# A change to a kernel

A Trainium2 kernel in raw Bass. Each change is traced through the code before it is run; then its result is given, and at the end why.

## The inputs

From the reference program:

~~~python
D_MODEL = 1024
BATCH = 1
SEQ = 256
DEPTH = 2
DEC_BATCH = 8
DEC_SEQ = 1
PAST_LEN = 2048
PAGE_SIZE = 128
N_EVEN = (DEPTH + 1) // 2
N_ODD = DEPTH // 2
MIX_A = D_MODEL // 2
MIX_B = D_MODEL - MIX_A
HG_HEAD_DIM = 128
HG_HEADS = MIX_A // HG_HEAD_DIM
GDN_HEAD_DIM = 128
GDN_HEADS = MIX_B // GDN_HEAD_DIM
GDN_CONV = 4
POOL_WINDOWS = (2, 4, 8, 16)
POOL_GROUPS = len(POOL_WINDOWS)
POOL_GROUP_DIM = D_MODEL // POOL_GROUPS
POOL_BUF = max(POOL_WINDOWS) - 1
D_FF = ((8 * D_MODEL // 3 + 127) // 128) * 128
IN_EVEN = 4 * MIX_A + 4 * MIX_B + 2 * GDN_HEADS
HG_CHUNK = 32
GDN_CHUNK = 64
EPS = 1e-6
kernel_name = 'hybrid_hgrn2_gdn_pool_decoder_step'
~~~

The reference program's inputs, by name, type and shape:

~~~text
x_prompt: float32 [1, 256, 1024]
x_sample: float32 [8, 1, 1024]
state_hgrn: float32 [1, 8, 4, 128, 128]
state_gdn: float32 [1, 8, 4, 128, 128]
state_gdn_conv: float32 [1, 8, 3, 1536]
state_pool: float32 [1, 8, 15, 1024]
hgrn_lb: float32 [1, 512]
w_in_even: float32 [1, 1024, 4104]
hgrn_norm_w: float32 [1, 128]
gdn_conv_w: float32 [1, 4, 1536]
gdn_a_log: float32 [1, 4]
gdn_dt_bias: float32 [1, 4]
gdn_norm_w: float32 [1, 128]
w_out_even: float32 [1, 1024, 1024]
pool_w_in: float32 [1, 1024, 1024]
pool_w_group: float32 [1, 4, 256, 256]
pool_scale: float32 [1, 1024]
norm_ffn1: float32 [2, 1024]
ffn1_w_gate: float32 [2, 1024, 2816]
ffn1_w_up: float32 [2, 1024, 2816]
ffn1_w_down: float32 [2, 2816, 1024]
norm_mix: float32 [2, 1024]
norm_ffn2: float32 [2, 1024]
ffn2_w_gate: float32 [2, 1024, 2816]
ffn2_w_up: float32 [2, 1024, 2816]
ffn2_w_down: float32 [2, 2816, 1024]
final_norm: float32 [1024]
~~~

## The kernel

This version passes the check below. Parts that the changes do not touch are left out, as marked.

~~~python
from contextlib import ExitStack
import numpy as np
import concourse.bass as bass
from concourse import mybir
F32 = mybir.dt.float32
F32R = mybir.dt.float32r
BF16 = mybir.dt.bfloat16
U16 = mybir.dt.uint16
ALU = mybir.AluOpType
ACT = mybir.ActivationFunctionType
P = 128
EPS = 1e-6
PROMPT, NSAMP = 256, 8
TOK = PROMPT + NSAMP
CH = PROMPT // P
D, DFF = 1024, 2816
KD, KF = D // P, DFF // P
BLK = 256
NB = DFF // BLK
HEADS, DH = 4, 128
MIX = D // 2
CONV = 4
CT = 3 * MIX // P
WINDOWS = (2, 4, 8, 16)
PBUF = max(WINDOWS) - 1
PAD = PBUF + 1
LEVELS = 7
SLOT = 1024
WARM, HOLD = 13, 8
RAW, SPL = 4, 4
LEAD = SPL - 1
READ = {1: 4, 2: 5, 4: 6, 5: 7}
GROUPS = (3, 2, 1, 0)
ORDER5 = (6, 7, 4, 5, 2, 3, 0, 1)
SUMB = (7, 5, 7, 7, 0, 2, 0)
POOLED = (8, 7, 8, 8, 7, 8, 7)
FFN_SLOTS = NB * 4 + KF
PROJ = [10, 11, 8, 9, 12, 13, 2, 3, 0, 1, 4, 5, 6, 7, 14, 15]
WO = [(0, 0), (1, 0), (0, 1), (1, 1), (2, 0), (2, 1), (3, 0), (3, 1)]
S_FFN = [0, FFN_SLOTS + 40, 2 * FFN_SLOTS + 40, 3 * FFN_SLOTS + 48]
S_PROJ = FFN_SLOTS
S_WOUT = S_PROJ + 32
S_PIN = 3 * FFN_SLOTS + 40
TOTAL = 4 * FFN_SLOTS + 48
assert S_PIN + 8 == S_FFN[3] and S_FFN[3] + FFN_SLOTS == TOTAL
C_NORM, C_SCALE, C_CONV, C_HGN, C_GDN, NPAR = 0, 56, 64, 112, 113, 114
def build(nc, A, O_):
# ... lines 48 to 51 left out
    FFN_W = [(f1g[0], f1u[0], f1d[0]), (f2g[0], f2u[0], f2d[0]),
             (f1g[1], f1u[1], f1d[1]), (f2g[1], f2u[1], f2d[1])]
    FFN_NORM = [0, 2, 3, 5]
    ctx = ExitStack()
    with ctx:
        def sb(name, shape, dt=F32, on=None):
            return (on or ctx).enter_context(nc.sbuf_tensor(name, shape, dt))
        def sem(name):
            return ctx.enter_context(nc.semaphore(name))
# ... lines 61 to 65 left out
        rstd = sb("rstd", [P, TOK])
        ident = sb("ident", [P, P])
        mean_w = sb("mean_w", [P, P])
        ones = sb("ones", [P, P])
# ... lines 70 to 74 left out
        WAB = sb("WAB", [P, KD, 8])
        SEL = sb("SEL", [P, 4, NSAMP])
# ... lines 77 to 84 left out
        XH = sb("XH", [P, KD * TOK])
        XL = sb("XL", [P, KD * TOK])
        HS1, HS2, TOTS = XL[:, 0:512], XL[:, 512:1024], XL[:, 1024:2048]
        PT = sb("PT", [P, 32, TOK])
        C = sb("C", [P, CT, TOK])
        O = sb("O", [P, KD, TOK])
        DEC = sb("DEC", [P, 8, P])
        AT = sb("AT", [P, 8, P])
# ... lines 93 to 95 left out
        TU = sb("TU", [P, 16, P])
        T = TU[:, 0:8, :]
        U = TU[:, 8:16, :]
        CROW = TU[:, :, :].rearrange("p i n -> p (i n)")[:, 0:CT * P]
        XVK = sb("XVK", [P, 24, P])
        X = XVK[:, 0:8, :]
        VT = XVK[:, 8:16, :]
        KT = XVK[:, 16:24, :]
        VN = sb("VN", [P, 8, P])
        KTf = KT.rearrange("p i n -> p (i n)")
        QK4 = KTf[:, 128:256].rearrange("p (h bh bl m) -> p h bh bl m", h=4, bh=2, bl=4)
        READS = KTf[:, 256:768]
        QE = sb("QE", [P, 4, P])
        S1 = sb("S1", [P, 4, P])
        S2 = sb("S2", [P, 4, P])
        PTf = PT[:, :, :].rearrange("p a b -> p (a b)")
        QP, KS = PTf[:, 16 * TOK:16 * TOK + 1024], PTf[:, 16 * TOK + 1024:16 * TOK + 2048]
        ATT = PTf[:, 16 * TOK + 2048:16 * TOK + 3072].rearrange("p (i n) -> p i n", n=P)
        HVT = PTf[:, 0:1024].rearrange("p (i n) -> p i n", n=P)
        HKT = PTf[:, 1024:2048].rearrange("p (i n) -> p i n", n=P)
        GG = sb("GG", [P, 4, TOK])
        SBUFS = sb("SBUFS", [P, 2, NSAMP, P])
        def SV(j):
            if j in (2, 3):
                return O[:, :, :].rearrange("p a t -> p (a t)")[:, (j - 2) * 1024:(j - 1) * 1024]\
                    .rearrange("p (b n) -> p b n", n=P)
            if j in (4, 5):
                return XH[:, (j - 4) * 1024:(j - 3) * 1024].rearrange("p (b n) -> p b n", n=P)
            return SBUFS[:, j % 2]
        RN = sb("RN", [P, TOK])
# ... lines 126 to 129 left out
        KVH = sb("KVH", [P, 2, 32], F32R)
        KV3 = sb("KV3", [P, 2, 3, 32])
        KM = sb("KM", [96, HEADS, P], F32R)
        VM = sb("VM", [96, NSAMP, P], F32R)
        fold = sb("fold", [96, 32])
        headm = sb("headm", [96, HEADS])
        diagm = sb("diagm", [96, NSAMP])
        WV = sb("WV", [P, 5, 32])
        CB = sb("CB", [P, CT, 24])
        SMALL = sb("SMALL", [P, 384])
        cnt = sb("cnt", [P, 4, 16])
        rinv = sb("rinv", [P, 3])
        GB = XVK[0:8, :, :].rearrange("p i n -> p (i n)")[:, 0:8 * TOK].rearrange("p (a t) -> p a t", a=8)
        ROWS2 = O[:, :, :].rearrange("p a b -> p (a b)")
        PBUFR = SBUFS[:, :, :, :].rearrange("p a b n -> p (a b n)")
        ps = ctx.enter_context(nc.psum_tensor("ps", [P, 8, 512], F32))
# ... lines 146 to 162 left out
        def st(name):
            if name not in stage_sem:
                stage_sem[name] = sem(name)
            return stage_sem[name]
# ... lines 167 to 171 left out
        def group_w(half):
            return (DEC, AT)[half][:, :, :].rearrange("p a b -> p (a b)").rearrange("p (a n) -> p a n", n=256)
        def tile_of(n, z):
            return ORDER5[z] if n == 5 else z
        def parts(n):
            return (x_hi, x_lo) if n == 1 else (xw_hi, xw_lo)
        def sum_bank(n):
            return SUMB[n]
        def v(base, i, per):
            return base if i is None else base + i * per
        def samples_stored(eng, bufs=range(6)):
            for r in bufs:
                eng.wait_ge(st(f"samp_out{r}"), 32 if r < 2 else 16)
        def mixer_space_free(eng):
            eng.wait_ge(st("stored"), 16 * 3)
            eng.wait_ge(st("hs2_out"), 16)
            samples_stored(eng)
        def half_cols(flat, l, side):
            return flat.rearrange("p (j two r) -> p j two r", two=2, r=1 << l)[:, :, side, :]
        @block.sync
        def _(sp):
            def load(s, src, i=None):
                if s >= RAW:
                    sp.wait_ge(lo_done, v(s - RAW + 1, i, 8))
                sp.dma_start(raw[:, s % RAW, :], src).then_inc(raw_in[s % RAW], 16)
            def cols(w, half, c0):
                return w[half * 512:(half + 1) * 512, :].rearrange("(k p) n -> p k n", p=P)[:, :, bass.ds(c0, BLK)]
            def load4(s, src, i=None):
                if s >= RAW:
                    sp.wait_ge(lo_done, v(s - RAW + 1, i, 8))
                sp.dma_start(raw[:, s % RAW, :].rearrange("p (k n) -> p k n", k=4), src)\
                    .then_inc(raw_in[s % RAW], 16)
# ... lines 204 to 233 left out
            for c in range(3):
# ... lines 235 to 237 left out
                else:
                    sp.dma_start(y_sample[:, 0, :], PTf[0:NSAMP, c * D:(c + 1) * D]).then_inc(st("y_out"), 16)
            sp.wait_ge(st("y_out"), 16 * 3)
        def even_scalar(act, tick, link, norm, root):
            A = nc.scalar
            def slots(lo, hi):
                for q in range(lo, hi):
                    tick(S_PROJ + q)
            def tap0(c0):
                act.wait_ge(p_ready, c0 // 2 + 2 if c0 == 8 else (2 if c0 == 4 else 4))
                for c in range(c0, c0 + 4):
                    w = C_CONV + (CONV - 1) * CT + c
                    ins = A.activation(C[:, c, 0:PROMPT], PT[:, 16 + c, 0:PROMPT], ACT.Identity, scale=par[:, w:w + 1])
                ins.then_inc(st("tap0"), 1)
# ... lines 252 to 254 left out
            act.wait_ge(st("conv_hist_T"), 1)
            A.copy(CB[:, :, :], ps[:, 6, 0:CT * 24].rearrange("p (c r) -> p c r", c=CT)).then_inc(st("conv_hist"), 1)
            tap0(4)
            act.wait_ge(st("gate_rows"), 1)
# ... lines 259 to 273 left out
            act.wait_ge(st("tok_T"), 1)
            A.copy(SMALL[:, 0:32], ps[:, 6, 0:32]).then_inc(st("gb_tok"), 1)
            act.wait_ge(st("conv"), 2)
            A.activation(C[:, 8:12, :], C[:, 8:12, :], ACT.Silu).then_inc(st("conv_silu"), 1)
            act.wait_ge(st("gb_rows_mm"), 1)
            A.activation(SMALL[:, 96:128], ps[:, 7, 0:32], ACT.Exp)
            A.copy(SMALL[:, 128:160], ps[:, 7, 32:64]).then_inc(st("bs"), 1)
            act.wait_ge(st("cum_mm"), 2)
            A.activation(QE[:, :, :], psA[:, 4:8, :], ACT.Exp)
# ... lines 283 to 291 left out
            def decay_state(j):
                act.wait_ge(st(f"samp_in{j if j < 6 else j - 6}"), 16 if j < 6 else 32)
                h = j % 4
                for b in range(NSAMP):
                    col = SMALL[:, 96 + 8 * h + b:97 + 8 * h + b] if j < 4 else GG[:, h, PROMPT + b:PROMPT + b + 1]
                    ins = A.activation(SV(j)[:, b, :], SV(j)[:, b, :], ACT.Identity, scale=col)
                ins.then_inc(st("samp_dec"), 1)
            act.wait_ge(st("bs"), 1)
            for j in range(4):
# ... lines 301 to 313 left out
            act.wait_ge(st("tiles_T"), 1)
            A.copy(VT[:, :, :], psB).then_inc(st("tiles_copied"), 1)
            slots(27, 28)
            A.activation(qpv, qa[:, :, 0:PROMPT], ACT.Silu)
            A.activation(SMALL[:, 224:256].rearrange("p (h b) -> p h b", h=4), qa[:, :, PROMPT:TOK],
                         ACT.Silu).then_inc(st("hg_in"), 1)
            slots(28, 30)
            act.wait_ge(st("samp_read"), 1)
            A.copy(READS, ps[:, 6, :]).then_inc(st("read_rows"), 1)
            slots(30, 31)
            act.wait_ge(st("tiles_T"), 3)
            act.wait_ge(st("hg_in"), 1)
            A.copy(HVT, psD).then_inc(st("tiles_copied"), 1)
            act.wait_ge(st("samp_vn"), 1)
            A.copy(KVH[:, 0, :].rearrange("p (h b) -> p h b", h=4), C[:, 4:8, PROMPT:TOK])
            A.copy(KVH[:, 1, :], WV[:, 0, :]).then_inc(st("kv_hi"), 1)
            slots(31, 32)
            gates = [lambda: A.activation(PT[:, 12:16, :], PT[:, 12:16, :], ACT.Sigmoid),
                     lambda: A.activation(PT[:, 28:32, :], PT[:, 28:32, :], ACT.Silu).then_inc(st("gates"), 1)]
            for l in range(1, LEVELS):
                act.wait_ge(st("inv_x"), l)
                if l == 1:
                    act.wait_ge(st("inv"), 1)
                A.copy(half_cols(Xf, l, 0), half_cols(psAf, l, 0)).then_inc(st("inv_xc"), 1)
                if l == 3:
                    act.wait_ge(p_ready, 16)
                    gates[0]()
                if l == 1:
                    act.wait_ge(st("kv3"), 1)
                    A.copy(KVH[:, 0, :], SMALL[:, 192:224])
                    A.copy(KVH[:, 1, :].rearrange("p (h b) -> p h b", h=4), PT[:, 8:12, PROMPT:TOK])\
                        .then_inc(st("kv_hi"), 1)
                if l == LEVELS - 1:
                    gates[1]()
                    act.wait_ge(st("gates"), 1)
                    A.activation(PT[:, 12:16, :], PT[:, 12:16, :], ACT.Identity, scale=par[:, C_HGN:C_HGN + 1])
                    A.activation(PT[:, 28:32, :], PT[:, 28:32, :], ACT.Identity, scale=par[:, C_GDN:C_GDN + 1])\
                        .then_inc(st("gates"), 1)
                if l in READ:
                    decay_state(READ[l])
                if l < LEVELS - 1:
                    act.wait_ge(st("inv_u"), l)
                    A.copy(U[:, :, :], psC).then_inc(st("inv"), 1)
            act.wait_ge(st("tiles_T"), 5)
            A.copy(HKT, psC).then_inc(st("tiles_copied"), 1)
            act.wait_ge(st("hs_mm"), 1)
            A.copy(HS1, ps[:, 2, :]).then_inc(st("hs1"), 1)
            act.wait_ge(st("s1_mm"), 1)
            A.copy(S1[:, :, :], psA[:, 0:4, :]).then_inc(st("s1"), 1)
            act.wait_ge(st("ho_mm"), 1)
            samples_stored(act, (2, 3))
            A.copy(O[:, 0:4, 0:PROMPT], psC.rearrange("p (h c) t -> p h (c t)", h=4)).then_inc(st("o_copied"), 1)
            act.wait_ge(st("o_copied"), 1)
            act.wait_ge(st("so"), 2)
            act.wait_ge(st("norm_ss"), 1)
            A.activation(hn[:, 0:4, :], O[:, 0:4, :], ACT.Square).then_inc(st("norm_sq"), 1)
# ... lines 370 to 372 left out
            act.wait_ge(st("o_mm"), 1)
            A.copy(O[:, 4:8, 0:P], psA[:, 0:4, :])
            A.copy(O[:, 4:8, P:2 * P], psA[:, 4:8, :]).then_inc(st("o_copied"), 1)
            act.wait_ge(st("o_copied"), 2)
            A.activation(hn[:, 4:8, :], O[:, 4:8, :], ACT.Square).then_inc(st("norm_sq"), 1)
# ... lines 378 to 380 left out
            for k in range(KD):
                if k % 4 == 0:
                    act.wait_ge(st("o_norm"), 2 * (k // 4) + 2)
                A.copy(x_hi[:, k, :], O[:, k, :]).then_inc(st("o_hi"), 1)
            for q in range(8):
                tick(S_WOUT + q)
# ... lines 387 to 389 left out
        def odd_scalar(act, tick, norm, root):
            tick(S_PIN)
            root(4)
            for q in range(1, 4):
                tick(S_PIN + q)
            for q in range(4, 8):
                tick(S_PIN + q)
            act.wait_ge(st("prow_T"), 1)
            nc.scalar.copy(C[0:23, 0:4, 0:256], ps[0:23, 0:2, :].rearrange("p b (i n) -> p (b i) n", n=256))\
                .then_inc(st("prow"), 1)
            norm(5)
        @block.scalar
        def _(act):
            chain = [0]
            def link(ins):
                chain[0] += 1
                ins.then_inc(act_chain, 1)
                act.wait_ge(act_chain, chain[0])
            def tick(s, i=None):
                w = s + LEAD
                if w >= TOTAL:
                    return
                if w >= SPL:
                    act.wait_ge(used, v(w - SPL + 1, i, 8))
                act.wait_ge(raw_in[w % RAW], v(16 * (w // RAW + 1), i, 16 * 8 // RAW))
                nc.scalar.copy(w_hi[:, w % SPL, :], raw[:, w % RAW, :]).then_inc(hi_done, 1)
            def square(n, z, d):
                act.wait_ge(x_done, 8 * n + z + 1)
                nc.scalar.activation(hn[:, d, :], x[:, d, :], ACT.Square).then_inc(sq_done, 1)
            def scaled(n, d):
                out = parts(n)[0][:, d, :] if n < 6 else XH[:, d * TOK:(d + 1) * TOK]
                nc.scalar.activation(out, x[:, d, :], ACT.Identity,
                                     scale=par[:, 8 * n + d:8 * n + d + 1]).then_inc(xwhi_done, 1)
            def norm(n, tiles=range(KD)):
                for z in tiles:
                    d = tile_of(n, z)
                    square(n, z, d)
                    scaled(n, d)
            def root(n):
                act.wait_ge(ss_done, n + 1)
                nc.scalar.activation(rstd[:, :], ps[:, sum_bank(n), 0:TOK], ACT.Sqrt, bias=eps[:, 0:1]).then_inc(root_done, 1)
            def ffn(n):
                s0, b0 = S_FFN[n], NB * n
                def silu(b, i=None):
                    act.wait_ge(gate_done, v(b + 1, i, 2))
                    if b:
                        act.wait_ge(prod_done, v(b, i, 2))
                    nc.scalar.activation(sg[:, :, :], pr[:, :, :], ACT.Silu).then_inc(silu_done, 1)
                def round_a(b, i=None):
                    act.wait_ge(prod_done, v(b + 1, i, 2))
                    f = 2 * (b - b0) if i is None else i * 4 + 2 * (b - b0)
                    nc.scalar.copy(a_hi[:, bass.ds(f, 2), :], pr[:, :, :]).then_inc(ahi_done, 1)
                def blk(b, i=None):
                    s = s0 + 4 * (b - b0)
# ... lines 444 to 469 left out
                tick(s1 + KF - 1)
            act.dma_start(PTf[0:NSAMP, 2 * D:3 * D], x_sample[:, 0, :]).then_inc(st("x_in2"), 16)
            for src, r in rows[:4]:
                act.dma_start(prow[8 * r:8 * r + 8, :], src.rearrange("(k p) -> k p", p=P)).then_inc(par_in, 16)
            for z in range(1, KD, 2):
                act.wait_ge(x_T, z + 1)
                nc.scalar.copy(x[:, z, :], ps[:, z, 0:TOK]).then_inc(st("x_odd"), 1)
            act.wait_ge(st("par_T"), 1)
            nc.scalar.copy(par[:, 0:C_CONV], ps[:, 0, TOK:TOK + C_CONV]).then_inc(st("par_ok"), 1)
            act.wait_ge(st("par_ok"), 1)
            act.wait_ge(const_done, 2)
# ... lines 481 to 495 left out
            act.wait_ge(st("par_T"), 2)
            nc.scalar.copy(par[:, C_CONV:NPAR], ps[:, 4, C_CONV:NPAR]).then_inc(st("par_ok"), 1)
            ffn(0)
            even_scalar(act, tick, link, norm, root)
# ... lines 500 to 513 left out
        def even_vector(dve, tick, link, residual, weighted, root_inverse):
            V = nc.vector
            def slots(lo, hi):
                for q in range(lo, hi):
                    tick(S_PROJ + q)
                    if q % 2 == 0 and q > 4:
                        evac(q // 2 - 1)
            def tap(c0, j):
                back = CONV - 1 - j
                for c in range(c0, c0 + 4):
                    w = C_CONV + j * CT + c
                    ins = V.scalar_tensor_tensor(C[:, c, back:PROMPT], PT[:, 16 + c, 0:PROMPT - back],
                                                 par[:, w:w + 1], C[:, c, back:PROMPT], ALU.mult, ALU.add)
                return ins
            def evac(n):
                dve.wait_ge(used, S_PROJ + 2 * n + 2)
                b, z = PROJ[n], 2 * ((n + 1) % 2)
                V.tensor_tensor(PT[:, 2 * b:2 * b + 2, :], ps[:, z:z + 2, 0:TOK], rstd2, ALU.mult)\
                    .then_inc(p_ready, 1)
# ... lines 533 to 545 left out
            link(V.tensor_tensor(GB[:, 7, :], ps[0:8, 7, 0:TOK], rstd[0:8, :], ALU.mult))
            V.tensor_scalar(GB[:, 0, :], GB[:, 7, :], ab8[:, 0:1], None, ALU.add).then_inc(st("gate_rows"), 1)
            dve.wait_ge(st("gate_rows"), 1)
            link(V.tensor_scalar(GB[:, 2, :], GB[:, 0, :], 0.0, None, ALU.max))
# ... lines 550 to 566 left out
            def wall(j):
                return par[:, C_CONV + j * CT:C_CONV + (j + 1) * CT].unsqueeze(2).broadcast_to([P, CT, NSAMP])
# ... lines 569 to 637 left out
            smp = slice(PROMPT, TOK)
            def hb(ap):
                return ap.rearrange("p (h b) -> p h b", h=4)
            vn, kq, tmp2 = WV[:, 0, :], WV[:, 1, :], WV[:, 2, :]
            V.tensor_tensor(hb(kq), C[:, 4:8, smp], C[:, 0:4, smp], ALU.mult).then_inc(st("samp_kq"), 1)
            dve.wait_ge(st("qk_zero"), 1)
            for bh in range(2):
                for y in range(2):
                    ins = V.tensor_copy(QK4[:, :, bh, :, 2 * bh + y],
                                        C[:, 4 * y:4 * y + 4, PROMPT + 4 * bh:PROMPT + 4 * bh + 4])
            ins.then_inc(st("qk4"), 1)
            rd = ps[:, 6, :].rearrange("p (h bl m) -> p h bl m", h=4, bl=4)[:, :, :, 0:4]\
                .rearrange("p h bl (bh y) -> p h bh bl y", bh=2)
            rdq = SMALL[:, 352:384]
            def hbb(ap):
                return ap.rearrange("p h (bh bl) -> p h bh bl", bh=2)
            def kv_parts(y, keys, values):
                dve.wait_ge(st("kv_hi"), y + 1)
                if y:
                    dve.wait_ge(st("kv_T"), 1)
                hi = KVH[:, :, :].bitcast(F32)
                k3, v3 = KV3[:, 0], KV3[:, 1]
                V.tensor_copy(k3[:, 0:2, :], hi[:, 0, :].unsqueeze(1).broadcast_to([P, 2, 32]))
                V.tensor_copy(v3[:, 0:3:2, :], hi[:, 1, :].unsqueeze(1).broadcast_to([P, 2, 32]))
                V.tensor_tensor(hb(k3[:, 2, :]), keys, hb(hi[:, 0, :]), ALU.subtract)
                V.tensor_tensor(hb(v3[:, 1, :]), values, hb(hi[:, 1, :]), ALU.subtract).then_inc(st("kv3"), 1)
            def kv_rows(y):
                dve.wait_ge(st("kv_T"), y + 1)
                if y:
                    dve.wait_ge(st("samp_outer"), 4)
                V.tensor_tensor(KM[:, :, :], ps[0:96, 7, 256:384].unsqueeze(1).broadcast_to([96, HEADS, P]),
                                headm[:, :].unsqueeze(2).broadcast_to([96, HEADS, P]), ALU.mult)
                V.tensor_tensor(VM[:, :, :], ps[0:96, 7, 384:512].unsqueeze(1).broadcast_to([96, NSAMP, P]),
                                diagm[:, :].unsqueeze(2).broadcast_to([96, NSAMP, P]), ALU.mult)\
                    .then_inc(st("kv_rows"), 1)
            idb = ident[:, :].unsqueeze(1).broadcast_to([P, 8, P])
            def mask(m):
                return lvl[:, m, :].bitcast(U16).unsqueeze(1).broadcast_to([P, 8, P])
# ... lines 676 to 684 left out
            V.copy_predicated(T[:, :, :], mask(LEVELS), psA).then_inc(st("inv_tc"), 1)
            dve.wait_ge(st("tok_T"), 1)
            dve.wait_ge(st("gb_rows_mm"), 1)
            V.memset(X[:, :, :], 0.0).then_inc(st("inv"), 1)
            slots(29, 30)
            dve.wait_ge(st("hg_in"), 1)
            link(V.tensor_scalar(SMALL[:, 224:256], SMALL[:, 224:256], DH ** -0.5, None, ALU.mult))
            V.tensor_tensor(WV[:, 3, :], SMALL[:, 192:224], SMALL[:, 224:256], ALU.mult).then_inc(st("samp_kq"), 1)
            V.tensor_scalar(QP, QP, DH ** -0.5, None, ALU.mult).then_inc(st("hg_q"), 1)
            slots(30, 31)
            V.memset(ATT[:, :, :], 0.0).then_inc(st("hg_merge"), 1)
            dve.wait_ge(st("read_T"), 1)
            V.tensor_copy(hbb(hb(rdq)), rd[:, :, :, :, 0])
            link(V.tensor_tensor(hbb(hb(tmp2)), hbb(C[:, 8:12, smp]), rd[:, :, :, :, 1], ALU.subtract))
            V.tensor_tensor(vn, tmp2, SMALL[:, 128:160], ALU.mult).then_inc(st("samp_vn"), 1)
            kv_parts(0, C[:, 4:8, smp], hb(vn))
            slots(31, 32)
            g = GG[:, :, 0:PROMPT]
            tots = []
# ... lines 704 to 726 left out
            def halves(m, l, side):
                return half_cols(lvl[:, m, :].bitcast(U16), l, side).unsqueeze(1)\
                    .broadcast_to([P, 8, P >> (l + 1), 1 << l])
            def merge(tile, m, l, side, flat):
                return V.copy_predicated(
                    tile.rearrange("p i (j two r) -> p i j two r", two=2, r=1 << l)[:, :, :, side, :],
                    halves(m, l, side),
                    flat.rearrange("p (i j two r) -> p i j two r", i=8, two=2, r=1 << l)[:, :, :, side, :])
            def new_state(j):
                dve.wait_ge(st("samp_dec"), j + 1)
                dve.wait_ge(st("samp_outer"), j + 1)
                V.tensor_tensor(SV(j), SV(j), psD, ALU.add).then_inc(st("samp_new"), 1)
            kv_rows(0)
            for r in range(LEVELS + 1):
# ... lines 741 to 755 left out
                    dve.wait_ge(st("inv"), r)
                    merge(U, r, r, 1, psAf).then_inc(st("inv"), 1)
                if r:
                    level_update(r - 1)
                new_state(r)
                if r == 1:
                    kv_parts(1, hb(SMALL[:, 192:224]), PT[:, 8:12, smp])
                if r == 3:
                    kv_rows(1)
            dve.wait_ge(st("tiles_T"), 4)
            V.tensor_tensor(KT[:, :, :], psA, SMALL[:, 80:88].unsqueeze(2).broadcast_to([P, 8, P]), ALU.mult)\
                .then_inc(st("kt"), 1)
            dve.wait_ge(st("vn_mm"), 1)
            V.tensor_tensor(VN[:, 0:4, :], psB[:, 0:4, :], beta[:, 0:4].unsqueeze(2).broadcast_to([P, 4, P]), ALU.mult)\
                .then_inc(st("vn"), 1)
            samples_stored(dve, (2, 3))
            dve.wait_ge(st("samp_kq_mm"), 2)
            dve.wait_ge(st("samp_read"), 5)
            V.tensor_tensor(WV[:, 2, :], ps[:, 7, 128:160], vn, ALU.mult)
            link(V.tensor_tensor(hb(WV[:, 4, :]), hb(ps[:, 7, 160:192]), PT[:, 8:12, smp], ALU.mult))
            V.tensor_tensor(O[:, 4:8, smp], hb(rdq), hb(WV[:, 2, :]), ALU.add).then_inc(st("so"), 1)
            V.tensor_tensor(O[:, 0:4, smp], hb(ps[:, 7, 0:32]), hb(WV[:, 4, :]), ALU.add).then_inc(st("so"), 1)
            totc = tots[-1].rearrange("p (h c) -> p h c", h=4)[:, :, 1:2].broadcast_to([P, 4, P])
            hs1v, hs2v = [a.rearrange("p (h n) -> p h n", h=4) for a in (HS1, HS2)]
            dve.wait_ge(st("hs1"), 1)
            dve.wait_ge(st("hg_lvl"), LEVELS + 1)
            link(V.tensor_tensor(hs2v, hs1v, totc, ALU.mult))
            dve.wait_ge(st("hs_mm"), 2)
            V.tensor_tensor(HS2, HS2, ps[:, 3, :], ALU.add).then_inc(st("hs2"), 1)
            dve.wait_ge(st("s1_mm"), 2)
            dve.wait_ge(st("ebt"), 1)
# ... lines 787 to 813 left out
            dve.wait_ge(st("s2_mm"), 1)
            V.tensor_tensor(S2[:, :, :], S2[:, :, :], psB[:, 4:8, :], ALU.add).then_inc(st("s2"), 1)
            gated(1)
            def out_ended(d):
                return used, S_WOUT + WO.index((d // 2, 1)) + 1
# ... lines 819 to 828 left out
        def odd_vector(dve, tick, link, residual, root_inverse):
            V = nc.vector
            W = PAD + TOK
# ... lines 832 to 875 left out
        def _(dve):
            chain = [0]
            def link(ins):
                chain[0] += 1
                ins.then_inc(dve_chain, 1)
                dve.wait_ge(dve_chain, chain[0])
            def tick(s, i=None):
                w = s + LEAD
                if w >= TOTAL:
                    return
                dve.wait_ge(hi_done, v(w + 1, i, 8))
                nc.vector.tensor_tensor(w_lo[:, w % SPL, :], raw[:, w % RAW, :],
                                        w_hi[:, w % SPL, :].bitcast(F32), ALU.subtract).then_inc(lo_done, 1)
            def residual(scale, ended, n=None, tiles=range(KD)):
                for z in tiles:
                    d = tile_of(n, z)
                    dve.wait_ge(*ended(d))
                    sc = scale if isinstance(scale, float) else scale[:, d:d + 1]
                    nc.vector.scalar_tensor_tensor(x[:, d, :], ps[:, (z + 2) % 8 if n == 5 else d, 0:TOK], sc, x[:, d, :], ALU.mult, ALU.add)\
                        .then_inc(x_done, 1)
                    if n is not None and n < 6 and z > tiles[0]:
                        weighted(n, z - 1)
                if n is not None and n < 6:
                    weighted(n, tiles[-1])
            def weighted(n, z):
                dve.wait_ge(xwhi_done, 8 * n + z + 1)
                d = tile_of(n, z)
                hi, lo = parts(n)
                nc.vector.scalar_tensor_tensor(lo[:, d, :], x[:, d, :], par[:, 8 * n + d:8 * n + d + 1],
                                               hi[:, d, :].bitcast(F32), ALU.mult, ALU.subtract)\
                    .then_inc(xwlo_done, 1)
            def root_inverse(n):
                dve.wait_ge(root_done, n + 1)
                nc.vector.reciprocal(rstd[:, :], rstd[:, :]).then_inc(rstd_done, 1)
                dve.wait_ge(rstd_done, n + 1)
            def ffn(n):
                s0, b0 = S_FFN[n], NB * n
                def gate(b, i=None):
                    dve.wait_ge(used, v(s0 + 4 * (b - b0) + 2, i, 8))
                    if b > b0:
                        dve.wait_ge(alo_done, v(b, i, 2))
                    st4 = 4 * ((b - b0 + (n == 3)) % 2)
                    nc.vector.tensor_tensor(pr[:, :, :], ps[:, st4:st4 + 2, 0:TOK], rstd2, ALU.mult)\
                        .then_inc(gate_done, 1)
                def factor(b, i=None):
                    dve.wait_ge(silu_done, v(b + 1, i, 2))
                    nc.vector.tensor_tensor(sg[:, :, :], sg[:, :, :], rstd2, ALU.mult).then_inc(sg_done, 1)
                def prod(b, i=None):
                    dve.wait_ge(sg_done, v(b + 1, i, 2))
                    dve.wait_ge(used, v(s0 + 4 * (b - b0) + 4, i, 8))
                    st4 = 4 * ((b - b0 + (n == 3)) % 2) + 2
                    nc.vector.tensor_tensor(pr[:, :, :], sg[:, :, :], ps[:, st4:st4 + 2, 0:TOK], ALU.mult)\
                        .then_inc(prod_done, 1)
                def lo_a(b, i=None):
                    dve.wait_ge(ahi_done, v(b + 1, i, 2))
                    f = 2 * (b - b0) if i is None else i * 4 + 2 * (b - b0)
                    nc.vector.tensor_tensor(a_lo[:, bass.ds(f, 2), :], pr[:, :, :],
                                            a_hi[:, bass.ds(f, 2), :].bitcast(F32), ALU.subtract)\
                        .then_inc(alo_done, 1)
# ... lines 935 to 1012 left out
            nc.vector.reciprocal(rinv[:, 0:2], ps[:, 1, 0:2])
            nc.vector.reciprocal(rinv[0:NSAMP, 2:3], ps[0:NSAMP, 1, 2:3]).then_inc(rstd_done, 1)
            dve.wait_ge(rstd_done, 7)
            dve.wait_ge(st("y_T"), 2)
            nc.vector.tensor_scalar(PTf[:, D:2 * D].rearrange("p (a b) -> p a b", a=2), ps[:, 4:6, :], rinv[:, 1:2],
                                    None, ALU.mult).then_inc(st("y_ok1"), 1)
        def even_tensor(pe, mm, three, blk_slot, first_slots, xw_slot):
# ... lines 1020 to 1023 left out
            def slots(lo, hi):
                for q in range(lo, hi):
                    n = q // 2
                    if n >= 2 and q % 2 == 0:
                        pe.wait_ge(p_ready, n - 1)
                    blk_slot(S_PROJ + q, q % 2, 2 * ((n + 1) % 2))
# ... lines 1030 to 1104 left out
            def key_query(y):
                pe.wait_ge(st("samp_kq"), y + 1)
                mm(ps[:, 7, 128 + 32 * y:160 + 32 * y], ones[:, :], WV[:, 1 + 2 * y, :], start=True, stop=True)\
                    .then_inc(st("samp_kq_mm"), 1)
            def kv_rows(y):
                pe.wait_ge(st("kv3"), y + 1)
                if y:
                    pe.wait_ge(st("kv_rows"), 1)
                for z in range(2):
                    ins = tr(ps[0:96, 7, 256 + 128 * z:384 + 128 * z], KV3[:, z].rearrange("p a b -> p (a b)"),
                             ident[:, :])
                ins.then_inc(st("kv_T"), 1)
# ... lines 1117 to 1119 left out
            slots(28, 29)
            pe.wait_ge(st("samp_dec"), 4)
            pe.wait_ge(st("qk4"), 1)
            for h in range(4):
                for bh in range(2):
                    for bl in range(4):
                        ins = mm(ps[32 * bl:32 * bl + 4, 6, h * P:(h + 1) * P], QK4[:, h, bh, bl, :],
                                 SV(h)[:, 4 * bh + bl, :], start=bh == 0, stop=bh == 1)
            ins.then_inc(st("samp_read"), 1)
            slots(29, 30)
            pe.wait_ge(st("read_rows"), 1)
            for h in range(4):
                ins = tr(ps[:, 6, h * P:(h + 1) * P], READS[:, h * P:(h + 1) * P], ident[:, :])
            ins.then_inc(st("read_T"), 1)
            slots(30, 31)
            pe.wait_ge(p_ready, 15)
            for i, (h, c) in enumerate(hc):
                ins = tr(psD[:, i, :], PT[:, 8 + h, c * P:(c + 1) * P], ident[:, :])
            ins.then_inc(st("tiles_T"), 1)
            slots(31, 32)
            kv_rows(0)
            pe.wait_ge(p_ready, 16)
            for r in range(LEVELS + 1):
# ... lines 1143 to 1150 left out
                    pe.wait_ge(st("tiles_copied"), 2)
                else:
                    pe.wait_ge(st("hg_lvl"), r)
                    pe.wait_ge(st("hg_merge"), r + 1)
                    if r >= 2:
                        pe.wait_ge(st("inv"), min(r, LEVELS - 1))
                for i in range(8):
                    ins = mm(psC[:, i, :], KS[:, i * P:(i + 1) * P], QP[:, i * P:(i + 1) * P], start=True, stop=True)
                ins.then_inc(st("hg_att"), 1)
                if inverse:
                    pe.wait_ge(st("inv_xc"), r)
                    pe.wait_ge(st("inv"), r)
                    for i in range(8):
                        l, m = (U, X) if r < LEVELS - 1 else (X, U)
                        ins = mm(psA[:, i, :], l[:, i, :], m[:, i, :], start=True, stop=True)
                    ins.then_inc(st("inv_t" if r < LEVELS - 1 else "inv_u"), 1)
                if r == 2:
                    key_query(1)
                    kv_rows(1)
                pe.wait_ge(st("kv_rows"), r // 4 + 1)
                if r - 1 in READ:
                    j = READ[r - 1]
                    pe.wait_ge(st("samp_dec"), j + 1)
                    for b in range(NSAMP):
                        c = 8 * (j - 4) + b
                        ins = mm(ps[:, 7, c:c + 1], SV(j)[:, b, :], SMALL[:, 224 + c:225 + c], start=True, stop=True)
                    ins.then_inc(st("samp_read"), 1)
                if r:
                    pe.wait_ge(st("samp_new"), r)
                vm = VM[:, :, :].rearrange("p b n -> p (b n)")
                for y in range(2):
                    ins = mm(ps[:, 2 + y, :], KM[:, r % 4, :], vm[:, 512 * y:512 * (y + 1)], start=True, stop=True)
                ins.then_inc(st("samp_outer"), 1)
                if 1 <= r < LEVELS - 1:
                    pe.wait_ge(st("inv_tc"), r + 1)
                    pe.wait_ge(st("hg_merge"), r + 2)
                    for i in range(8):
                        ins = tr(psC[:, i, :], T[:, i, :], ident[:, :])
                    ins.then_inc(st("inv_u"), 1)
            pe.wait_ge(st("inv"), LEVELS)
            for i, (c, h) in enumerate(ch):
                ins = tr(psA[:, i, :], C[:, 4 + h, c * P:(c + 1) * P], ident[:, :])
            ins.then_inc(st("tiles_T"), 1)
            pe.wait_ge(st("hg_lvl"), LEVELS + 1)
            pe.wait_ge(st("hg_merge"), LEVELS + 2)
            for i in range(8):
                ins = tr(psC[:, i, :], KS[:, i * P:(i + 1) * P], ident[:, :])
            ins.then_inc(st("tiles_T"), 1)
            for h in range(4):
                ins = mm(psB[:, h, :], U[:, h, :], VT[:, h, :], start=True, stop=True)
            ins.then_inc(st("vn_mm"), 1)
            pe.wait_ge(st("tiles_copied"), 2)
            pe.wait_ge(st("tiles_copied"), 3)
            pe.wait_ge(st("samp_new"), 8)
            for y in range(2):
                for h in range(4):
                    ins = mm(ps[:, 2 + y, h * P:(h + 1) * P], HKT[:, 2 * h + y, :], HVT[:, 2 * h + y, :], start=True,
                             stop=True)
# ... lines 1209 to 1229 left out
            def mean_squares(y, bank):
                pe.wait_ge(st("norm_sq"), y + 2)
                for d in range(4):
                    ins = mm(ps[0:4, bank, 0:TOK], emean[:, d, 0:4], hn[:, 4 * y + d, :], start=d == 0, stop=d == 3)
                ins.then_inc(st("norm_ss"), 1)
            def factors(y, f):
                pe.wait_ge(st("norm_r"), y + 2)
                for h in range(4):
                    ins = mm(ps[:, 4 * y + h, 0:TOK], ident[:, h:h + 1].broadcast_to([P, P]), f, start=True,
                             stop=True)
                ins.then_inc(st("norm_bc"), 1)
# ... lines 1241 to 1248 left out
            ins.then_inc(st("o_mm"), 1)
            pe.wait_ge(st("so"), 2)
            for h in range(4):
                ins = mm(psB[:, 4 + h, :], KT[:, 4 + h, :], VN[:, 4 + h, :], start=True, stop=True)
# ... lines 1253 to 1270 left out
        def odd_tensor(pe, mm, three, first_slots, xw_slot):
            tr = nc.tensor.transpose
            W = PAD + TOK
# ... lines 1274 to 1305 left out
        def _(pe):
            mm = nc.tensor.matmul
            def three(out, s, c0, hi, lo, first, last):
                wh = w_hi[:, s % SPL, c0:c0 + P]
                wl = w_lo[:, s % SPL, c0:c0 + P]
                mm(out, wh, hi, start=first, stop=False)
                mm(out, wh, lo, start=False, stop=False)
                return mm(out, wl, hi, start=False, stop=last)
            def blk_slot(s, half, banks, i=None, k_wait=None, hi=x_hi, lo=x_lo, order=range(KD)):
                pe.wait_ge(lo_done, v(s + 1, i, 8))
                for k in order[4 * half:4 * half + 4]:
                    if k_wait:
                        pe.wait_ge(*k_wait(k))
                    for j in range(2):
                        ins = three(ps[:, banks + j, 0:TOK], s, k % 4 * BLK + j * P, hi[:, k, :], lo[:, k, :],
                                    k == order[0], k == order[-1])
                ins.then_inc(used, 1)
                return ins
            def xw_slot(s, half, banks, n=None, i=None):
                order = ORDER5 if n == 5 else range(KD)
                blk_slot(s, half, banks, i, n is not None and (lambda k: (xwlo_done, 8 * n + order.index(k) + 1)),
                         *parts(n), order)
            def norm(n):
                alone = POOLED[n] < KD
                if alone:
                    pe.wait_ge(sq_done, 8 * n + KD)
                    mm(ps[:, sum_bank(n), 0:TOK], mean_w[:, :], hn[:, KD - 1, :], start=True, stop=False)
                pe.wait_ge(pooled, n + 1)
                mm(ps[:, sum_bank(n), 0:TOK], mean_w[:, :], hn[:, tile_of(n, 0), :], start=not alone, stop=True)\
                    .then_inc(ss_done, 1)
            def first_slots(s, banks, n):
                pe.wait_ge(x_done, 8 * n + (4 if n == 5 else banks + 2))
                xw_slot(s, 0, banks, n)
                xw_slot(s + 1, 1, banks, n)
                norm(n)
            def opening(banks):
# ... lines 1342 to 1351 left out
                pe.wait_ge(st("conv_par_in"), 16 * 3)
                nc.tensor.transpose(ps[:, 4, 0:NPAR], prow[0:NPAR, :], ident[0:NPAR, 0:NPAR]).then_inc(st("par_T"), 1)
                xw_slot(2, 0, banks + 2)
                xw_slot(3, 1, banks + 2)
# ... lines 1356 to 1384 left out
                def down(f, ds, i=None):
                    hi, lo = (a_hi[:, f, :], a_lo[:, f, :]) if i is None else \
                        [a[:, bass.ds(i * 8 + f, 1), :].rearrange("p a t -> p (a t)") for a in (a_hi, a_lo)]
                    for d in ds:
                        ins = three(ps[:, d, 0:TOK], s1 + f, d * P, hi, lo, f == 0, f == KF - 1)
                    return ins
# ... lines 1391 to 1438 left out
            def back(c, half):
                n = P if c < CH else NSAMP
                for d in range(4 * half, 4 * half + 4):
                    ins = nc.tensor.transpose(ps[0:n, 2 + 2 * c + half, d % 4 * P:(d % 4 + 1) * P],
                                              XH[:, d * TOK + c * P:d * TOK + c * P + n], ident[:, :])
                return ins
# ... lines 1445 to 1461 left out
        def _(pool):
            G = nc.gpsimd
            n_chain = [0]
            def link(ins):
                n_chain[0] += 1
                ins.then_inc(pool_chain, 1)
                pool.wait_ge(pool_chain, n_chain[0])
# ... lines 1469 to 1480 left out
            def sum_squares(n):
                acc = hn[:, tile_of(n, 0), :]
                pool.wait_ge(sq_done, 8 * n + 1)
                for z in range(1, POOLED[n]):
                    pool.wait_ge(sq_done, 8 * n + z + 1)
                    ins = G.tensor_tensor(acc, acc, hn[:, tile_of(n, z), :], ALU.add)
                    if z < POOLED[n] - 1:
                        link(ins)
                ins.then_inc(pooled, 1)
# ... lines 1490 to 1513 left out
            for gi, w in enumerate(WINDOWS):
                link(G.affine_select(out=SEL[:, gi, :], in_=SEL[:, gi, :], compare_op=ALU.is_ge, fill=0.0,
                                     base=-(PBUF - (w - 1)), pattern=[[-PBUF, NSAMP]], channel_multiplier=1))
                ins = G.affine_select(out=SEL[:, gi, :], in_=SEL[:, gi, :], compare_op=ALU.is_ge, fill=0.0,
                                      base=PBUF - 1, pattern=[[PBUF, NSAMP]], channel_multiplier=-1)
            ins.then_inc(st("consts"), 1)
            outs = [0]
            def store(dst, src):
                outs[0] += 16
                pool.dma_start(dst, src).then_inc(st("stored"), 16)
# ... lines 1524 to 1537 left out
            def load_state(j):
                src = (state_gdn if j < 4 else state_hgrn)[0, :, j % 4]
                pool.dma_start(SV(j), src.rearrange("b k v -> k b v")).then_inc(st(f"samp_in{j if j < 6 else j - 6}"), 16)
            load_state(0)
            load_state(1)
            pool.wait_ge(st("conv_hist_T"), 1)
            load_state(2)
            load_state(3)
            G.memset(KTf[:, 128:256], 0.0).then_inc(st("qk_zero"), 1)
            pool.wait_ge(st("crow"), 1)
            pool.dma_start(conv_p[0, 0], CROW[0:3, :]).then_inc(st("conv_rows_out"), 16)
            pool.dma_start(conv_s[0, :, CONV - 2, :], CROW[3:11, :]).then_inc(st("conv_rows_out"), 16)
            pool.wait_ge(used, S_PROJ + 32)
            load_state(4)
            load_state(5)
            for j in range(8):
                pool.wait_ge(st("samp_new"), j + 1)
                dst = (gdn_s if j < 4 else hg_s)[0, :, j % 4]
                pool.dma_start(dst.rearrange("b k v -> k b v"), SV(j)).then_inc(st(f"samp_out{j if j < 6 else j - 6}"), 16)
                if 1 <= j <= 2:
                    pool.wait_ge(st(f"samp_out{j - 1}"), 16)
# ... lines 1559 to 1569 left out
            samples_stored(pool, (0, 1))
            pool.dma_start(PBUFR[0:NSAMP * PBUF, 0:D], state_pool[0].rearrange("b r n -> (b r) n"))\
                .then_inc(st("pbuf_in"), 16)
            sum_squares(4)
            pool.wait_ge(st("prow"), 1)
            prows = C[:, 0:4, 0:256]
            store(pool_p[0, 0].rearrange("t (a n) -> t a n", a=4), prows[0:PBUF])
            store(pool_s[0, :, PBUF - 1, :].rearrange("t (a n) -> t a n", a=4), prows[PBUF:PBUF + NSAMP])
            sum_squares(5)
            sum_squares(6)
            pool.wait_ge(st("stored"), outs[0])
_INS = ["x_prompt", "x_sample", "state_hgrn", "state_gdn", "state_gdn_conv", "state_pool", "w_in_even",
# ... lines 1582 to 1584 left out
_OUTS = [(1, PROMPT, D), (NSAMP, 1, D), (1, 1, HEADS, DH, DH), (1, 1, HEADS, DH, DH), (1, 1, CONV - 1, 3 * MIX),
         (1, 1, PBUF, D), (1, NSAMP, HEADS, DH, DH), (1, NSAMP, HEADS, DH, DH), (1, NSAMP, CONV - 1, 3 * MIX),
         (1, NSAMP, PBUF, D)]
def kernel(**inputs):
    from concourse import bacc
    from concourse.bass_utils import run_bass_kernel_spmd
    nc = bacc.Bacc("TRN2", target_bir_lowering=False, num_devices=1)
    arrays, ins, outs = {}, [], []
    for name in _INS:
        a = np.ascontiguousarray(inputs[name])
        arrays[f"in_{name}"] = a
        ins.append(nc.dram_tensor(f"in_{name}", a.shape, mybir.dt.from_np(a.dtype), kind="ExternalInput").ap())
    for i, shape in enumerate(_OUTS):
        outs.append(nc.dram_tensor(f"out_{i}", shape, F32, kind="ExternalOutput").ap())
# ... lines 1599 to 1602 left out
~~~

## The check

Each version is built for the chip and then run in the instruction-level simulator with its race detector on. The run must end, and the outputs must be finite and agree with the reference within bounds. A version can fail by a data race, a semaphore race, a deadlock, NaN or inf, wrong values, a read of memory that it has not written, or a refusal by the build. The simulator fills memory that was never written with NaN and refuses most reads of bytes that still belong to an earlier tile. The race detector takes semaphore waits and drains, with what follows from them, as order. Queue order serves between TensorE's matmuls and transposes, except in the row-tile case below; on another engine it does not order a compute instruction's write after an earlier compute instruction's read, whatever the distance. It also counts as data races, when nothing orders them, two engines on one PSUM bank and 32-partition quadrant, reads included; two matmuls from different row tiles of one tiling mode into one bank and quadrant; and two Pool instructions in which different Q7 cores both read or both write the same 16 partitions, the cores being counted from each operand's start partition. A wait on an engine's compute instruction covers its earlier compute instructions. Most reads of SBUF or PSUM bytes last written under another tensor's name are refused, padding included.

## Change 1, to the kernel above

~~~diff
--- before.py
+++ after.py
@@ -105,6 +105,8 @@
         KTf = KT.rearrange("p i n -> p (i n)")
         QK4 = KTf[:, 128:256].rearrange("p (h bh bl m) -> p h bh bl m", h=4, bh=2, bl=4)
         READS = KTf[:, 256:768]
+        HQ4 = KTf[:, 768:896].rearrange("p (y z bh bl m) -> p y z bh bl m", y=2, z=2, bh=2, bl=4)
+        HREADS = (KTf[:, 896:1024], KTf[:, 0:128])
         QE = sb("QE", [P, 4, P])
         S1 = sb("S1", [P, 4, P])
         S2 = sb("S2", [P, 4, P])
@@ -330,6 +332,9 @@
             slots(31, 32)
             gates = [lambda: A.activation(PT[:, 12:16, :], PT[:, 12:16, :], ACT.Sigmoid),
                      lambda: A.activation(PT[:, 28:32, :], PT[:, 28:32, :], ACT.Silu).then_inc(st("gates"), 1)]
+            def read_rows(y):
+                act.wait_ge(st("samp_read"), y + 2)
+                A.copy(HREADS[y], ps[:, 6, 128 * y:128 * y + 128]).then_inc(st("read_rows"), 1)
             for l in range(1, LEVELS):
                 act.wait_ge(st("inv_x"), l)
                 if l == 1:
@@ -345,6 +350,7 @@
                         .then_inc(st("kv_hi"), 1)
                 if l == LEVELS - 1:
                     gates[1]()
+                    read_rows(1)
                     act.wait_ge(st("gates"), 1)
                     A.activation(PT[:, 12:16, :], PT[:, 12:16, :], ACT.Identity, scale=par[:, C_HGN:C_HGN + 1])
                     A.activation(PT[:, 28:32, :], PT[:, 28:32, :], ACT.Identity, scale=par[:, C_GDN:C_GDN + 1])\
@@ -354,6 +360,8 @@
                 if l < LEVELS - 1:
                     act.wait_ge(st("inv_u"), l)
                     A.copy(U[:, :, :], psC).then_inc(st("inv"), 1)
+                if l == 3:
+                    read_rows(0)
             act.wait_ge(st("tiles_T"), 5)
             A.copy(HKT, psC).then_inc(st("tiles_copied"), 1)
             act.wait_ge(st("hs_mm"), 1)
@@ -691,6 +699,18 @@
             link(V.tensor_scalar(SMALL[:, 224:256], SMALL[:, 224:256], DH ** -0.5, None, ALU.mult))
             V.tensor_tensor(WV[:, 3, :], SMALL[:, 192:224], SMALL[:, 224:256], ALU.mult).then_inc(st("samp_kq"), 1)
             V.tensor_scalar(QP, QP, DH ** -0.5, None, ALU.mult).then_inc(st("hg_q"), 1)
+            dve.wait_ge(st("qk_zero"), 2)
+            hq = SMALL[:, 224:256].rearrange("p (y z bh bl) -> p y z bh bl", y=2, z=2, bh=2)
+            for z in range(2):
+                for bh in range(2):
+                    ins = V.tensor_copy(HQ4[:, :, z, bh, :, 2 * z + bh], hq[:, :, z, bh, :])
+            ins.then_inc(st("qk4"), 1)
+            rdh = SMALL[:, 256:288].rearrange("p (y z bh bl) -> p y z bh bl", y=2, z=2, bh=2)
+            def read_columns(y):
+                dve.wait_ge(st("read_T"), y + 2)
+                V.tensor_copy(rdh[:, y].rearrange("p z bh bl -> p (z bh) bl"),
+                              ps[:, 6, 256 + 128 * y:384 + 128 * y].rearrange("p (bl m) -> p m bl", bl=4)[:, 0:4, :])\
+                    .then_inc(st("qk4"), 1)
             slots(30, 31)
             V.memset(ATT[:, :, :], 0.0).then_inc(st("hg_merge"), 1)
             dve.wait_ge(st("read_T"), 1)
@@ -762,6 +782,9 @@
                     kv_parts(1, hb(SMALL[:, 192:224]), PT[:, 8:12, smp])
                 if r == 3:
                     kv_rows(1)
+                if r == 5:
+                    read_columns(0)
+            read_columns(1)
             dve.wait_ge(st("tiles_T"), 4)
             V.tensor_tensor(KT[:, :, :], psA, SMALL[:, 80:88].unsqueeze(2).broadcast_to([P, 8, P]), ALU.mult)\
                 .then_inc(st("kt"), 1)
@@ -770,11 +793,11 @@
                 .then_inc(st("vn"), 1)
             samples_stored(dve, (2, 3))
             dve.wait_ge(st("samp_kq_mm"), 2)
-            dve.wait_ge(st("samp_read"), 5)
+            dve.wait_ge(st("qk4"), 4)
             V.tensor_tensor(WV[:, 2, :], ps[:, 7, 128:160], vn, ALU.mult)
             link(V.tensor_tensor(hb(WV[:, 4, :]), hb(ps[:, 7, 160:192]), PT[:, 8:12, smp], ALU.mult))
             V.tensor_tensor(O[:, 4:8, smp], hb(rdq), hb(WV[:, 2, :]), ALU.add).then_inc(st("so"), 1)
-            V.tensor_tensor(O[:, 0:4, smp], hb(ps[:, 7, 0:32]), hb(WV[:, 4, :]), ALU.add).then_inc(st("so"), 1)
+            V.tensor_tensor(O[:, 0:4, smp], hb(SMALL[:, 256:288]), hb(WV[:, 4, :]), ALU.add).then_inc(st("so"), 1)
             totc = tots[-1].rearrange("p (h c) -> p h c", h=4)[:, :, 1:2].broadcast_to([P, 4, P])
             hs1v, hs2v = [a.rearrange("p (h n) -> p h n", h=4) for a in (HS1, HS2)]
             dve.wait_ge(st("hs1"), 1)
@@ -1157,6 +1180,10 @@
                 for i in range(8):
                     ins = mm(psC[:, i, :], KS[:, i * P:(i + 1) * P], QP[:, i * P:(i + 1) * P], start=True, stop=True)
                 ins.then_inc(st("hg_att"), 1)
+                if r in (4, 7):
+                    y = r // 7
+                    pe.wait_ge(st("read_rows"), y + 2)
+                    tr(ps[:, 6, 256 + y * P:256 + (y + 1) * P], HREADS[y], ident[:, :]).then_inc(st("read_T"), 1)
                 if inverse:
                     pe.wait_ge(st("inv_xc"), r)
                     pe.wait_ge(st("inv"), r)
@@ -1168,12 +1195,15 @@
                     key_query(1)
                     kv_rows(1)
                 pe.wait_ge(st("kv_rows"), r // 4 + 1)
-                if r - 1 in READ:
-                    j = READ[r - 1]
-                    pe.wait_ge(st("samp_dec"), j + 1)
-                    for b in range(NSAMP):
-                        c = 8 * (j - 4) + b
-                        ins = mm(ps[:, 7, c:c + 1], SV(j)[:, b, :], SMALL[:, 224 + c:225 + c], start=True, stop=True)
+                if r in (3, 6):
+                    y = r // 6
+                    pe.wait_ge(st("samp_dec"), 6 + 2 * y)
+                    pe.wait_ge(st("qk4"), 2)
+                    for z in range(2):
+                        for bh in range(2):
+                            for bl in range(4):
+                                ins = mm(ps[32 * bl:32 * bl + 4, 6, y * P:(y + 1) * P], HQ4[:, y, z, bh, bl, :],
+                                         SV(4 + 2 * y + z)[:, 4 * bh + bl, :], start=z + bh == 0, stop=z + bh == 2)
                     ins.then_inc(st("samp_read"), 1)
                 if r:
                     pe.wait_ge(st("samp_new"), r)
@@ -1196,6 +1226,7 @@
             for i in range(8):
                 ins = tr(psC[:, i, :], KS[:, i * P:(i + 1) * P], ident[:, :])
             ins.then_inc(st("tiles_T"), 1)
+            pe.wait_ge(st("qk4"), 4)
             for h in range(4):
                 ins = mm(psB[:, h, :], U[:, h, :], VT[:, h, :], start=True, stop=True)
             ins.then_inc(st("vn_mm"), 1)
@@ -1544,6 +1575,7 @@
             load_state(2)
             load_state(3)
             G.memset(KTf[:, 128:256], 0.0).then_inc(st("qk_zero"), 1)
+            G.memset(KTf[:, 768:896], 0.0).then_inc(st("qk_zero"), 1)
             pool.wait_ge(st("crow"), 1)
             pool.dma_start(conv_p[0, 0], CROW[0:3, :]).then_inc(st("conv_rows_out"), 16)
             pool.dma_start(conv_s[0, :, CONV - 2, :], CROW[3:11, :]).then_inc(st("conv_rows_out"), 16)
~~~

### Trace

1. Hunks in order.
- Names: HQ4 = KTf 768:896 as (y2,z2,bh2,bl4,m4); HREADS = KTf 896:1024 and KTf 0:128, all inside XVK.
- ACT: `read_rows(y)` waits samp_read y+2, copies ps bank 6 columns 128y to 128y+128, increments read_rows. It is called at the end of l=3 and in l=6.
- DVE: waits qk_zero 2, makes four copies SMALL 224:256 to HQ4, qk4 becomes 2. `read_columns(y)` reads bank 6 columns from 256+128y into SMALL 256:288 and increments qk4. Calls are at the end of r=5 and after the loop.
- DVE: the wait samp_read 5 becomes qk4 4; the O sum reads SMALL 256:288.
- PE: transposes at r=4 and 7 into bank 6 from column 256+128y; reads at r=3 and 6 into bank 6 from column 128y; wait qk4 4 before vn_mm.
- Pool: a second memset and a second qk_zero increment.

2. Do the HQ4 shapes and values hold? 128 = 2·2·2·4·4, so m=4. `HQ4[:, :, z, bh, :, 2 * z + bh]` is [P,2,4], and `hq[:, :, z, bh, :]` is [P,2,4]. SMALL column 224+8h+b with h=2y+z and b=4bh+bl matches `SV(4 + 2 * y + z)[:, 4 * bh + bl, :]`. Row 2z+bh of quadrant bl then receives the product for (z,bh); the other three rows get zeros from the memset. Start falls on (0,0) and stop on (1,1), once per quadrant bl. The Trainium skill's PSUM page says `first_mm` clears bits per bank and quadrant, and no other group is open in bank 6 here. The values are right.

3. Does the readback invert this layout? Transposing HREADS[y] puts partition 32bl+m into column 256+128y+32bl+m. The view `(bl m) -> p m bl` cut to m 0:4 gives [P,4,4] in (m, bl), and the target is (z bh, bl). With m=2z+bh, the result lands at 16y+8z+4bh+bl = 8h+b, as the O sum expects.

4. Who writes HQ4 before its reads? Pool memsets it, qk_zero 2 follows, and DVE waits for 2 before the copies. The scaled SMALL 224:256 is behind `link`. PE waits qk4 2 at r=3. The unselected m columns come from the memset. The writes and the reads of these bytes here all go through XVK, so no other name comes between them. GB covers XVK flat 0:2112 on partitions 0:8, so it touches KTf 0:64; HREADS[1] is written only at l=6, long after the gate rows went through tok_T. This closes on printed lines except for the omitted gate work.

5. Is KT overwritten too early? DVE writes all of KT after `read_columns(1)`, which waits read_T 3. That is PE's transpose of HREADS[1] at r=7, issued after the HQ4 reads. PE completes matmuls in program order, so every PE read is covered.

6. Semaphore counts. samp_read: 1, then 2 at r=3 and 3 at r=6; ACT waits for 2 and 3. read_rows: 1, 2, 3; PE waits for 2 at r=4 and 3 at r=7. read_T: 1, 2, 3. qk4: 1 (QK4), 2 (HQ4), 3 (`read_columns(0)`), 4 (`read_columns(1)`), all from DVE. No value can be met by another engine's increment.

7. Can it hang? PE r=3 needs samp_dec 6, which decay_state(5) at ACT l=2 supplies. ACT ends l=3 on samp_read 2, which PE gives after inv_xc 3. PE r=4 needs read_rows 2, given at the end of l=3. PE r=6 needs samp_dec 8, from l=5. ACT l=6 issues inv_xc 6 before `read_rows(1)`, so PE r=6 reaches its read. DVE r=5 needs read_T 2, given in PE r=4. PE's wait qk4 4 comes after r=7, where read_T 3 is given. No cycle appears.

8. Bank 6 now has three engines. First round: PE writes columns 0:128 at r=3, ACT reads after samp_read 2, PE writes 256:384 at r=4 after read_rows 2, and DVE reads 256:384 after read_T 2. What orders that last read before PE's next write to bank 6, the r=6 matmuls into columns 128:256? Their waits are:
`pe.wait_ge(st("samp_dec"), 6 + 2 * y)` and `pe.wait_ge(st("qk4"), 2)`.
qk4 2 is the HQ4 copy, made before the loop. `read_columns(0)` makes it 3, and nothing waits for 3 before r=6. The quadrants coincide: PE writes partitions 32bl to 32bl+3 in all four, and DVE reads all 128.

9. Might another PE wait cover it? DVE's r=5 tail is level_update(4), new_state(5), `read_columns(0)`. Waits of PE up to the r=6 read:
- hg_lvl 6: the final need of 8 fits one early increment plus level_update(0..6), so 6 is level_update(4), before the read.
- hg_merge 7: one memset plus one per trip gives 7 at DVE r=5's merge, before the read.
- inv 6: X memset plus ACT's U copies l=1..5.
- inv_xc 6: ACT l=6, after inv_x 6. The incrementer of inv_x is in left-out lines.
- kv_rows 2: DVE r=3.
- samp_dec 8: ACT l=5, whose samp_in1 32 comes from Pool's early load.
- samp_new 5 at PE r=5 is new_state(4); samp_new 6 is waited for only after the r=6 read, and is new_state(5), still ahead of `read_columns(0)`.
None follows `read_columns(0)` in DVE's order. inv_x looks like PE's own product count: ACT copies psA directly after it, and inv_xc is ACT's answer. The inverse chain needs DVE only through inv_tc 6, the T merge of trip 5.

10. Consequence: PE at r=6 may write bank 6 while DVE reads it. The columns differ, but the Trainium skill says a different address in the same bank and quadrant still collides. The r=7 transpose into 384:512 waits read_rows 3, from ACT, so it adds no DVE order either.

11. Remaining places. ACT's `read_rows(1)` is ordered after r=6 by samp_read 3, and PE r=7 by read_rows 3. The vn_mm write into psB is held by qk4 4. ACT reads all 128 rows of bank 6, where other rows hold finite older transposes. SMALL 256:288 has no other printed user. The O sum's qk4 4 wait covers DVE's own write. All operands are legal: fp32, and one PSUM input at most.

12. Weighing: values, counts and progress hold. The fault is the unordered pair in bank 6, DVE's `read_columns(0)` against PE's r=6 matmuls, since PE waits for qk4 2 where 3 marks the read done. The only doubt is the unseen incrementer of inv_x. The forecast is a data race in PSUM bank 6.

Verdict before the run: it fails with a data race (chance of passing: 12 in 100).

### Result

The version failed with a data race.

~~~text
PsumBankConflict: PSUM bank conflict (core 0): PE WRITE(ps) and the earlier DVE READ(ps) both use PSUM bank 6, partitions 0-31, and nothing orders them: the earlier instruction is DVE instruction #384 and engine PE is only synchronized with DVE instructions through #382.
Prior Instruction I-2806 : DVE TensorCopy wait:S[read_T]>=2 out=[dt.float32@SMALL_set+256:[[384, 128], [1, 16]]] in=[dt.float32@ps_set+3328:[[4096, 128], [1, 4], [32, 4]]]  update:S[qk4]++1
Current Instruction I-5799 :  PE Matmult wait:S[qk4]>=2 out=[dt.float32@ps_set+3200:[[4096, 4], [1, 128]]] in=[dt.float32@SBUFS_set:[[2048, 128], [1, 128]], dt.float32@XVK_set+2880:[[3072, 128], [1, 4]]] start_tensor_calc=True stop_tensor_calc=False tile_size=(128, 32) tile_position=(0, 0) 
~~~

## Trying a fix

Steps 8 to 10 found this fault. DVE #384, waiting for `read_T` 2 and reading at 3328, is `read_columns(0)`; the PE matmul at 3200, waiting for `qk4` 2, opens the r=6 group. Bank 6 starts at 3072. PE's DVE knowledge ends at #382; `qk4` 3 marks the read.

~~~diff
--- before.py
+++ after.py
@@ -1199,5 +1199,5 @@
                     y = r // 6
                     pe.wait_ge(st("samp_dec"), 6 + 2 * y)
-                    pe.wait_ge(st("qk4"), 2)
+                    pe.wait_ge(st("qk4"), 2 + y)
                     for z in range(2):
                         for bh in range(2):
~~~

At r=3 the wait stays 2; at r=6 it becomes 3, which only a finished `read_columns(0)` supplies. That read needs `read_T` 2 from r=4, and `new_state(5)` before it needs `samp_outer` 6 from r=5, so no cycle shows. ACT's later bank 6 copy inherits the order through `samp_read` 3. The remaining risk is a left-out user of `SMALL` 256:288, of the `HREADS` bytes or of the `samp_read` counts; a pass is likely. Chance of passing: 86 in 100.

The patched version passed the check.

The pass confirms that `2 + y` orders the r=6 matmuls after `read_columns(0)` and that the wait ends. The feared left-out users of `SMALL`, `HREADS` and `samp_read` caused no failure in this check. The patch cures the fault: r=3 still waits for 2, the new wait is the one edge that was missing, and the batched reads stay. A simulator pass settles nothing about the chip.

## Why change 1 failed

A wait orders a write to a PSUM bank after an earlier read only if its value cannot be reached before that read ends; disjoint columns do not lift the need. Before the change these products went to bank 7, and DVE read them behind `samp_read` 5.

On a chip, the Trainium skill's PSUM page says a TensorE write with a VectorE access in one bank and quadrant raises `PSUM_COLLISION` and can return wrong data.

The trace in hindsight. Step 8 decided it, and its count of qk4 holds, as do samp_dec 8 and samp_new 5 and 6. Step 9 rested on left-out lines for hg_lvl, hg_merge and inv_tc, and on a guess that inv_x "looks like PE's own product count"; the printed product increments inv_t or inv_u, so the source of inv_x is not shown. The message settles that doubt for this pair: PE is synchronized with DVE only through #382. In step 10, read_rows 3 indeed adds no DVE order, but the r=7 transpose is likely held by hg_merge 8, by step 9's count a merge in DVE trip 6, after the read. In the patched version the r=6 wait orders it as well.

To carry over. When a change makes several engines take turns in one PSUM bank, check before each later write round that a wait covers a value which the last reader of the round before can raise only once its read is done, directly or through another engine, even where the columns differ; a reused semaphore with an older value orders nothing new.
